# A change to a kernel

A Trainium2 kernel in raw Bass. Each change is traced through the code before it is run; then its result is given, and at the end why.

## The inputs

From the reference program:

~~~python
D_MODEL = 1024
BATCH = 1
SEQ = 256
DEPTH = 2
DEC_BATCH = 8
DEC_SEQ = 4
PAST_LEN = 2048
PAGE_SIZE = 128
N_MIXERS = 2
N_A_LAYERS = (DEPTH + 1) // 2
N_B_LAYERS = DEPTH // 2
D_RNN = D_MODEL
N_RG_BLOCKS = 16
RG_BLOCK = D_RNN // N_RG_BLOCKS
RG_CONV_W = 4
RG_C = 8.0
D_CONV = D_MODEL
CONF_CONV_W = 31
N_KEYS = 128
N_EXPERTS = N_KEYS * N_KEYS
N_RHEADS = 8
D_KEY = 256
D_HALF = D_KEY // 2
TOPK = 16
EXPERT_BLOCK = 128
EPS = 1e-6
kernel_name = 'hawk_conformer_peer_hybrid_step'
~~~

The reference program's inputs, by name, type and shape:

~~~text
x_prompt: float32 [1, 256, 1024]
x_sample: float32 [8, 4, 1024]
state_rglru_h: float32 [1, 8, 1024]
state_rglru_conv: float32 [1, 8, 3, 1024]
state_conformer_conv: float32 [1, 8, 30, 1024]
norm_mix: float32 [2, 1024]
norm_ffn: float32 [2, 1024]
norm_final: float32 [1024]
rg_w_in: float32 [1, 1024, 2048]
rg_conv_w: float32 [1, 4, 1024]
rg_conv_b: float32 [1, 1024]
rg_w_a: float32 [1, 16, 64, 64]
rg_b_a: float32 [1, 1024]
rg_w_i: float32 [1, 16, 64, 64]
rg_b_i: float32 [1, 1024]
rg_lambda: float32 [1, 1024]
rg_w_out: float32 [1, 1024, 1024]
cf_w_pw1: float32 [1, 1024, 2048]
cf_b_pw1: float32 [1, 2048]
cf_dw_w: float32 [1, 31, 1024]
cf_dw_b: float32 [1, 1024]
cf_ln_g: float32 [1, 1024]
cf_ln_b: float32 [1, 1024]
cf_w_pw2: float32 [1, 1024, 1024]
cf_b_pw2: float32 [1, 1024]
peer_w_q: float32 [2, 1024, 2048]
peer_sub_keys: float32 [2, 8, 2, 128, 128]
peer_u: float32 [2, 16384, 1024]
peer_v: float32 [2, 16384, 1024]
~~~

## The kernel

This version passes the check below. Parts that the changes do not touch are left out, as marked.

~~~python
from contextlib import ExitStack
import concourse.bass as bass
from concourse import mybir
ALU = mybir.AluOpType
ACT = mybir.ActivationFunctionType
AX_X = mybir.AxisListType.X
F32 = mybir.dt.float32
F32R = mybir.dt.float32r
BF16 = mybir.dt.bfloat16
U32 = mybir.dt.uint32
P = 128
D = 1024
CH = D // P
TP = 256
NSEQ, SL = 8, 4
# ... lines 16 to 22 stand in the diff
EPS = 1e-6
RG_C = 8.0
LOWEST = -3.0e38
DEPTH = 2
SLOTS = 4
LEAD = 3
# ... lines 29 to 31 left out
IN0, IN_N = 0, 16
OUT0, OUT_N = 16, 8
# ... lines 34 to 51 left out
LAYER = layer_slabs()
SLABS = len(LAYER)
TOTAL = DEPTH * SLABS
PASSES = 5
PASS_HALF = (0, 1, 0, 1, 0)
PASS_ENDS = [max(r for r, s in enumerate(LAYER) if s[0] == "V" and s[3] == p) for p in range(PASSES)]
PASS_STARTS = [min(r for r, s in enumerate(LAYER) if s[0] == "V" and s[3] == p) for p in range(PASSES)]
V_AT = [r for r, s in enumerate(LAYER) if s[0] == "V"]
V_INDEX = {r: i for i, r in enumerate(V_AT)}
# ... lines 61 to 66 stand in the diff
GATES = sum(GCH)
ROUTED = 76
def gate_schedule():
    at = []
    for b in range(4):
        kind = [(s[0], s[2] // HT * 2 + (s[2] % HT >= HS)) if s[0] in "UV" else None for s in LAYER]
        made = max(r for r, k in enumerate(kind) if k == ("U", b))
        first = ROUTED if b == 0 else made + 1
        last = min(r for r, k in enumerate(kind) if k == ("V", b)) - 4
        if b == 1:
            first = min(r for r, k in enumerate(kind) if k == ("V", 0))
        room = [1.5 if LAYER[r][0] == "V" else 2.3 for r in range(first, last + 1)]
        total, done, r = sum(room), 0.0, first - 1
        for c in range(GCH[b]):
            while done <= total * c / GCH[b] and r < last:
                r += 1
                done += room[r - first]
            at.append(r)
    return at
# ... lines 86 to 96 stand in the diff
SCORED = 9
TURN_AT = (72, 74)
EXP_AT = (54, 67, 73)
PICKS_AT = (73, 75)
COLS, _n = {}, 0
for _name, _w in (("norm_mix", 16), ("norm_ffn", 16), ("norm_final", 8), ("rg_conv_w", 32),
                  ("rg_conv_b", 8), ("rg_b_a", 8), ("rg_b_i", 8), ("rg_lambda", 8),
                  ("cf_b_pw1", 16), ("cf_dw_w", CF_W * 8), ("cf_dw_b", 8), ("cf_ln_g", 8),
# ... lines 105 to 110 left out
ZEXT = TP + CF_W - 1 + NSEQ * (SL + CF_W - 1)
ZEXT_S = TP + CF_W - 1
ZROW = SL + CF_W - 1
def build(nc, x0, stream, cols_d, keys_d, blocks_d, cstate_d, y_d, h_d, rgc_d, cfp_d, cfs_d):
    with ExitStack() as ctx:
        def sb(name, shape, dt=F32):
            return ctx.enter_context(nc.sbuf_tensor(name, shape, dt))
        def sem(name):
            return ctx.enter_context(nc.semaphore(name))
        x = sb("x", [P, CH, T])
        act_hi = sb("act_hi", [P, CH, T], F32R)
        act_lo = sb("act_lo", [P, CH, T], F32R)
        land = sb("land", [P, SLOTS, D])
# ... lines 124 to 133 left out
        ones = sb("ones", [P, P])
        rstd = sb("rstd", [P, T])
# ... lines 136 to 139 left out
        h_last = sb("h_last", [P, CH, 1 + NSEQ])
        rg_last = sb("rg_last", [P, CH, 1 + NSEQ, RG_W - 1])
        flat = hidden[:, :, :].rearrange("p a t -> p (a t)")
        def view(base, lo, *dims):
            n = 1
            for d in dims:
                n *= d
            v = base[:, lo:lo + n]
            names = "abcd"[:len(dims)]
            if len(dims) > 1:
                v = v.rearrange(f"p ({' '.join(names)}) -> p {' '.join(names)}",
                                **dict(zip(names, dims)))
            return v
        CT = CH * T
        gate = view(flat, 0, CH, T)
        xc = view(flat, CT, CH, T)
        r_h = view(flat, 2 * CT, CH, T)
        i_g = view(flat, 3 * CT, CH, T)
        a_g = view(flat, 4 * CT, CH, T)
        u_g = view(flat, 5 * CT, CH, T)
        ext = view(flat, 6 * CT, CH, EXT)
        z_ext = view(flat, 0, CH, ZEXT)
# ... lines 162 to 168 stand in the diff
        scores = [view(flat, SCORE_SLOT * T + u * GROUPS * KEYS, (GROUPS, GROUPS, 4)[u], KEYS) for u in range(3)]
        top_v = [view(flat, TOP_SLOT * T + u * GROUPS * TOPK, (GROUPS, GROUPS, 4)[u], TOPK) for u in range(3)]
        top_i = [view(flat, TOP_SLOT * T + TOPS + u * GROUPS * TOPK, (GROUPS, GROUPS, 4)[u], TOPK).bitcast(U32)
                 for u in range(3)]
        A, B, C, E = 0, 2304, 4352, 6400
        work_f = work[:, :]
        work_b = work[:, :].bitcast(BF16)
        sq = view(work_f, A, CH, T)
        keys = view(work_f, B, GROUPS, KEYS)
        blocks = view(work_f, C, 2, CH, P)
# ... lines 179 to 185 stand in the diff
        pos_ab = [view(work_f, E + 256, 2, h, TOPK).bitcast(U32) for h in (HEADS, HEADS, 2)]
        pos_f = [view(work_b, 2 * (E + 512), h, 2, TOPK) for h in (HEADS, HEADS, 2)]
        top_f = [view(work_b, 2 * (E + 640), 2 * h, TOPK, 2) for h in (HEADS, HEADS, 2)]
        hot = [view(work_b, 2 * C, 2 * h, TOPK, TOPK) for h in (HEADS, HEADS, 2)]
        iota_rep = view(work_b, 2 * (E + 896), KEYS, 2)
        picks_b = view(work_b, 2 * (E + 1024), 2, T)
        gate_terms = view(work_b, 2 * (E + 1312), TERMS, T)
        iota_a = view(work_b, 2 * (E + 1744), TOPK, TOPK)
# ... lines 194 to 200 left out
        ps = ctx.enter_context(nc.psum_tensor("ps", [P, 8, 512], F32))
        LIN, NORM, GBANK, ACC = 0, 2, 2, 4
        SMP_BANK = 7
# ... lines 204 to 206 left out
        w_hi_ready = sem("w_hi_ready")
        lo_by_pool = sem("lo_by_pool")
        lo_by_dve = sem("lo_by_dve")
        slab_used = sem("slab_used")
        evacuated = [sem("evacuated_0"), sem("evacuated_1")]
        acc_done = sem("acc_done")
        loaded = sem("loaded")
        loaded_l = sem("loaded_l")
        consts_ready = sem("consts_ready")
        x_updated = sem("x_updated")
        sq_act = sem("sq_act")
        sq_dve = sem("sq_dve")
        summed = sem("summed")
        std_ready = sem("std_ready")
        src_ready = sem("src_ready")
        silu_ready = sem("silu_ready")
        act_hi_ready = sem("act_hi_ready")
# ... lines 224 to 242 left out
        g_hi_ready = sem("g_hi_ready")
        g_lo_ready = sem("g_lo_ready")
        step = sem("step")
        glu_ready = sem("glu_ready")
# ... lines 247 to 252 stand in the diff
        block = ctx.enter_context(nc.Block())
        def pairs(v):
            return v.rearrange("p a (n two) -> p a n two", two=2)
        def per_token(v, shape):
            return v.rearrange("p (a two) -> p a two", two=2).unsqueeze(2).to_broadcast(shape)
        def of_token(v, t):
# ... lines 259 to 271 stand in the diff
        def block_of(r):
            e = LAYER[r][2]
            return 2 * (e // HT) + (e % HT >= HS)
        @block.sync
        def _(sp):
            sp.dma_start(x[:, :, :], x0).then_inc(loaded, 16)
            sp.dma_start(cols[:, :], cols_d).then_inc(loaded, 16)
            for n in range(TOTAL):
                if n >= SLOTS:
                    ready, count = lo_ready(n - SLOTS)
                    sp.wait_ge(ready, count)
                place = n // SLABS * SLABS + LAYER[n % SLABS][1]
                sp.dma_start(land[:, n % SLOTS, :], stream[place]).then_inc(landed[n % SLOTS], 16)
            for c in range(CH):
                sp.wait_ge(src_ready, SRC_FINAL + c + 1)
                sp.dma_start(y_d[:, c, :], sq[:, c, :]).then_inc(stored, 16)
            sp.wait_ge(stored, 16 * (CH + CF_STORES))
            sp.wait_ge(states_out, 32)
        @block.gpsimd
        def _(pool):
            nc.gpsimd.memset(ones[:, :], 1.0).then_inc(consts_ready, 1)
            nc.gpsimd.memset(ident[:, :], 0.0).then_inc(consts_ready, 1)
            nc.gpsimd.memset(blocks, 0.0).then_inc(consts_ready, 1)
            nc.gpsimd.iota(iota[:, :], pattern=[[1, KEYS]], base=0, channel_multiplier=0,
                           allow_small_or_imprecise_dtypes=True).then_inc(consts_ready, 1)
            pool.wait_ge(consts_ready, 4)
            nc.gpsimd.affine_select(out=ident[:, :], in_=ident[:, :], compare_op=ALU.not_equal,
# ... lines 299 to 305 stand in the diff
                                            ALU.subtract).then_inc(lo_by_pool, 1)
        @block.scalar
        def _(act):
            def tap_diagonals(c):
                for k in range(SIDE_TAPS):
                    if c:
# ... lines 312 to 317 stand in the diff
                m = n % SLOTS
                act.wait_ge(landed[m], 16 * (n // SLOTS) + 16)
                if n >= SLOTS:
                    act.wait_ge(slab_used, n - SLOTS + 1)
                nc.scalar.copy(w_hi[:, m, :], land[:, m, :]).then_inc(w_hi_ready, 1)
            def square(c, x_count):
                act.wait_ge(x_updated, x_count)
                nc.scalar.activation(sq[:, c, :], x[:, c, :], ACT.Square).then_inc(sq_act, 1)
            def root(n):
                act.wait_ge(summed, n + 1)
                nc.scalar.activation(rstd[:, :], ps[:, NORM, 0:T], ACT.Sqrt, bias=EPS,
                                     scale=1.0 / D).then_inc(std_ready, 1)
            def publish(ready, base):
                for c in range(CH):
                    act.wait_ge(ready, base + c + 1)
                    nc.scalar.copy(act_hi[:, c, :], sq[:, c, :]).then_inc(act_hi_ready, 1)
            def layer(L):
                base = L * SLABS
                use = L * USES
# ... lines 337 to 343 left out
                if L == 0:
                    for n in range(IN_N):
# ... lines 346 to 348 left out
                        if n < CH:
# ... lines 350 to 353 left out
                            ).then_inc(evacuated[n % 2], 1)
                        else:
                            nc.scalar.activation(gate[:, c, :], ps[:, LIN + n % 2, 0:T],
                                                 ACT.Gelu_apprx_tanh).then_inc(evacuated[n % 2], 1)
                    for c in range(CH):
                        for m, (dst, bias) in enumerate(((r_h, "rg_b_a"), (i_g, "rg_b_i"))):
                            act.wait_ge(block_done, 2 * c + m + 1)
                            nc.scalar.activation(dst[:, c, :], ps[:, NORM + m, 0:T], ACT.Sigmoid,
                                                 bias=col(bias, c)).then_inc(block_read, 1)
                    act.wait_ge(decay_ready, 1)
                    act.wait_ge(block_read, 2 * CH)
                    for c in range(CH):
                        nc.scalar.activation(a_g[:, c, :], r_h[:, c, :], ACT.Exp,
                                             scale=decay[:, 0, c:c + 1]).then_inc(lru_act, 1)
                        nc.scalar.activation(u_g[:, c, :], r_h[:, c, :], ACT.Tanh,
                                             scale=decay[:, 1, c:c + 1]).then_inc(lru_act, 1)
                    for half in range(2):
                        act.wait_ge(lru_dve, half + 1)
                        part = u_g[:, 4 * half:4 * half + 4, :]
                        nc.scalar.activation(part, part, ACT.Sqrt).then_inc(lru_act, 1)
                    publish(src_ready, SRC_LRU)
                else:
                    for n in range(IN_N):
                        split(base + IN0 + n + LEAD)
                        if n % 2:
                            tap_diagonals(n // 2)
                            continue
                        used(IN0 + n)
                        c = n // 2
                        if c >= 2:
# ... lines 384 to 416 stand in the diff
                        act.wait_ge(scored, SCORED * L + u + 1)
                        nc.scalar.copy(scores[u % 2][:, 4 * b:4 * b + 4, :].rearrange("p g k -> p (g k)"),
                                       ps[:, score_bank(u), :]).then_inc(scores_copied, 1)
                    if b == 3:
                        act.wait_ge(scored, SCORED * (L + 1))
                        nc.scalar.copy(scores[2].rearrange("p g k -> p (g k)"),
                                       ps[:, SMP_BANK, :]).then_inc(scores_copied, 1)
                for n in range(Q_N):
                    split(base + Q0 + n + LEAD)
                    if n % 4 == 1 and n > 1:
# ... lines 427 to 432 stand in the diff
                    kind = LAYER[r][0]
                    if r + 1 < SLABS and LAYER[r + 1][0] == "V":
                        v, b = V_INDEX[r + 1], block_of(r + 1)
                        ring = 2 * (v % 2)
                        if v >= 2:
                            act.wait_ge(slab_used, base + V_AT[v - 2] + 1)
                        elif L:
                            act.wait_ge(slab_used, base)
                        act.wait_ge(gated, GATES * L + GATE0[b] + GCH[b])
# ... lines 442 to 447 stand in the diff
                        if r == PICKS_AT[u]:
                            act.wait_ge(picks_turned, 2 * L + u + 1)
                            nc.scalar.copy(picks[:, :, u * P:u * P + P],
                                           ps[:, ACC + u, 0:3 * P].rearrange("p (k t) -> p k t", k=3)
# ... lines 452 to 457 left out
                    if kind == "U":
# ... lines 459 to 467 left out
                        nc.scalar.activation(hidden[:, e % HT, :], ps[:, LIN + U_INDEX[r] % 2, 0:T],
                                             ACT.Gelu_apprx_tanh).then_inc(evacuated[U_INDEX[r] % 2], 1)
            act.wait_ge(consts_ready, 3)
            act.dma_start(keys, keys_d[0]).then_inc(loaded_l, 16)
            for m in range(2):
                for b in range(2):
                    act.dma_start(blocks[64 * b:64 * b + 64, m, :, 64 * b:64 * b + 64],
                                  blocks_d[m, b]).then_inc(loaded_l, 16)
            for n in range(LEAD):
                split(n)
            act.wait_ge(decay_exp, 1)
            nc.scalar.activation(decay[:, 1, :], decay[:, 0, :], ACT.Exp).then_inc(decay_exp, 1)
# ... lines 480 to 499 stand in the diff
            def late_sum(n, early):
                if early:
                    pe.wait_ge(sq_dve, SQ_DVE[n])
                    for c in range(4, CH):
                        sum_chunk(c, c == 4, False)
                else:
                    for c in range(4):
                        pe.wait_ge(sq_act, SQ_ACT[n] - 3 + c)
                        mm = sum_chunk(c, False, c == 3)
                    mm.then_inc(summed, 1)
# ... lines 510 to 513 left out
            def linear(n, bank, read, count, published=None):
                ready, at = lo_ready(n)
                pe.wait_ge(ready, at)
                if count:
                    pe.wait_ge(read, count)
                for c in range(CH):
                    if published is not None:
                        pe.wait_ge(act_lo_ready, published * CH + c + 1)
                    mm = three_terms(ps[:, LIN + bank, 0:T], slice(c * P, c * P + P), n % SLOTS,
                                     act_hi[:, c, :], act_lo[:, c, :], c == 0, c == CH - 1)
                mm.then_inc(slab_used, 1)
            def v_slab(L, r):
                n, p, v = L * SLABS + r, LAYER[r][3], V_INDEX[r]
                first, last = r == PASS_STARTS[p], r == PASS_ENDS[p]
                ring, m = 2 * (v % 2), n % SLOTS
                ready, at = lo_ready(n)
                pe.wait_ge(ready, at)
# ... lines 531 to 535 left out
                if first or last:
                    for c in range(4):
# ... lines 538 to 540 left out
                        mm = term(1, c)
                        if last and c < 3:
                            mm.then_inc(acc_done, 1)
                    mm.then_inc(slab_used, 1)
                else:
                    for ii in range(2):
                        for c in range(4):
                            mm = term(ii, c)
                    mm.then_inc(slab_used, 1)
            def expand(L, b, c):
# ... lines 551 to 556 left out
                for t in range(GTOK[b]):
                    for k in range(TERMS):
                        mm = nc.tensor.matmul(ps[:, GBANK + g % 2, t * n:(t + 1) * n], of_token(j, t),
                                              of_token(terms[k], t), start=(k == 0), stop=(k == TERMS - 1))
                mm.then_inc(expanded, 1)
            def conv_taps(c):
                pe.wait_ge(glu_ready, c + 1)
                if c >= 2:
                    pe.wait_ge(taps_read, c - 1)
                for k in range(SIDE_TAPS):
                    pe.wait_ge(diag_ready, SIDE_TAPS * c + k + 1)
                    nc.tensor.matmul(ps[:, NORM + c % 2, 0:TP], diag[:, k, :], z_ext[:, c, k:k + TP],
                                     start=(k == 0), stop=(k == SIDE_TAPS - 1)).then_inc(tap_added, 1)
            def score(L, b):
                if b == 0:
                    pe.wait_ge(loaded_l, 16 * (5, 7)[L])
                for k in range(2):
                    pe.wait_ge(evacuated[k], L * USES + USE_Q + 2 * b + 2)
                for u in (2 * b, 2 * b + 1):
                    if u >= 5:
                        pe.wait_ge(scores_copied, SCORED * L + u - 4)
                    for g in range(4):
                        mm = nc.tensor.matmul(ps[:, score_bank(u), g * KEYS:(g + 1) * KEYS],
                                              q_t[:, 4 * b + g, (u % 2) * P:(u % 2) * P + P],
                                              keys[:, 4 * b + g, :], start=True, stop=True)
                    mm.then_inc(scored, 1)
                for g in range(4):
                    mm = nc.tensor.matmul(ps[32 * b:32 * b + 32, SMP_BANK, g * KEYS:(g + 1) * KEYS],
                                          q_t[:, 4 * b + g, TP:T], keys[:, 4 * b + g, :], start=True, stop=True)
                if b == 3:
                    mm.then_inc(scored, 1)
            def turn_picks(L, u):
                pe.wait_ge(picks_ready, 3 * L + u + 1)
                pe.wait_ge(scores_copied, SCORED * (L + 1))
                for kind in range(3):
                    mm = nc.tensor.transpose(ps[:, ACC + u, kind * P:kind * P + P], picks_tok[:, u, kind, :],
                                             ident[:, :])
                mm.then_inc(picks_turned, 1)
            def layer(L):
# ... lines 596 to 602 stand in the diff
                    linear(base + IN0 + n, n % 2, evacuated[n % 2], use + USE_IN + n // 2,
# ... lines 604 to 609 stand in the diff
                    pe.wait_ge(loaded_l, 16 * 5)
                    for c in range(CH):
                        pe.wait_ge(conv_done, c + 1)
                        for m in range(2):
                            if c:
                                pe.wait_ge(block_read, 2 * c + m - 1)
# ... lines 616 to 623 stand in the diff
                        linear(base + OUT0 + n, n, evacuated[n], use + USE_Q, PUB_OUT[L] if n == 0 else None)
                    else:
                        linear(base + OUT0 + n, n % 2, x_updated, L * X_ALL + n - 1)
                        pe.wait_ge(sq_act, SQ_ACT[sums] - CH + n - 1)
                        sum_chunk(n - 2, n == 2, False)
                for c in (CH - 2, CH - 1):
                    pe.wait_ge(sq_act, SQ_ACT[sums] - CH + c + 1)
                    mm = sum_chunk(c, False, c == CH - 1)
                mm.then_inc(summed, 1)
# ... lines 633 to 661 left out
        def _(dve):
            steps = [0]
            V = nc.vector
            def did(ins):
                steps[0] += 1
                ins.then_inc(step, 1)
            def settle():
                dve.wait_ge(step, steps[0])
            def invert(n):
                dve.wait_ge(std_ready, n + 1)
                did(V.reciprocal(rstd[:, :], rstd[:, :]))
                settle()
            def normed(n, name, c0):
                invert(n)
                for c in range(CH):
# ... lines 677 to 684 stand in the diff
            def decay_columns():
                lam, s, e = col("rg_lambda", 0, CH), decay[:, 0, :], decay[:, 1, :]
                t = [view(work_f, E + CH * k, CH) for k in range(5)]
                did(V.tensor_scalar(t[0], lam, -1.0, None, ALU.mult))
# ... lines 689 to 691 left out
                V.tensor_scalar(s, t[1], -1.0, None, ALU.mult).then_inc(decay_exp, 1)
# ... lines 693 to 714 left out
                V.tensor_scalar(decay[:, 1, :], t[3], RG_C, None, ALU.mult).then_inc(decay_ready, 1)
            def seqs(v):
                return v.rearrange("p (s w) -> p s w", s=NSEQ)
            def rg_mixer():
                for c in range(CH):
                    dve.wait_ge(evacuated[c % 2], USE_IN + c // 2 + 1)
                    for k in range(RG_W):
# ... lines 722 to 724 left out
                        for n, (dst, src) in enumerate(pairs):
                            if k == 0:
                                ins = V.tensor_scalar(dst, src, w, col("rg_conv_b", c), ALU.mult, ALU.add)
                            else:
                                ins = V.scalar_tensor_tensor(out=dst, in0=src, scalar=w, in1=dst,
                                                             op0=ALU.mult, op1=ALU.add)
                            if k == RG_W - 1 and n == 1:
                                ins.then_inc(conv_done, 1)
# ... lines 733 to 736 left out
                V.tensor_copy(rg_last[:, :, 0, :], ext[:, :, TP:EXT_S]).then_inc(states_ready, 1)
                for c in range(CH):
                    V.tensor_copy(rg_last[:, c, 1:, :],
                                  seqs(ext[:, c, EXT_S:EXT])[:, :, SL:]).then_inc(states_ready, 1)
# ... lines 741 to 745 left out
                for half in range(2):
# ... lines 747 to 750 left out
                    V.scalar_tensor_tensor(out=u_g[:, h4, :], in0=tmp[:, h4, :], scalar=1.0,
                                           in1=u_g[:, h4, :], op0=ALU.add,
                                           op1=ALU.mult).then_inc(lru_dve, 1)
# ... lines 754 to 757 left out
                for half in range(2):
# ... lines 759 to 771 left out
                    if half == 0:
                        dve.wait_ge(evacuated[0], USE_Q)
                        dve.wait_ge(evacuated[1], USE_Q)
                    settle()
                    for c in range(4 * half, 4 * half + 4):
                        V.tensor_tensor(sq[:, c, :], r_h[:, c, :], gate[:, c, :],
                                        ALU.mult).then_inc(src_ready, 1)
                publish(PUB_OUT[0])
                V.tensor_copy(h_last[:, :, 0:1], r_h[:, :, TP - 1:TP]).then_inc(states_ready, 1)
# ... lines 781 to 792 stand in the diff
                    V.scalar_tensor_tensor(out=z_ext[:, c, CF_W - 1:ZEXT_S], in0=ps[:, LIN + 1, 0:TP],
                                           scalar=b, in1=glu_gate[:, c % 2, 0:TP],
                                           op0=ALU.add, op1=ALU.mult).then_inc(glu_ready, 1)
                    V.scalar_tensor_tensor(
# ... lines 797 to 803 stand in the diff
                        "p (k c) -> p c k", c=CH)[:, c, :]
                    zs = z_ext[:, c, ZEXT_S:ZEXT]
# ... lines 806 to 843 stand in the diff
                    bias = 0.0 if L == 0 else col("cf_b_pw2", n)
# ... lines 845 to 851 stand in the diff
                V.tensor_tensor(w_lo[:, k, :], land[:, k, :], w_hi[:, k, :].bitcast(F32),
                                ALU.subtract).then_inc(lo_by_dve, 1)
            def first_level(L, u, g0):
                s, tv, ti = scores[u], top_v[u], top_i[u]
                four = range(g0, g0 + 4)
                for g in four:
                    ins = V.max(tv[:, g, 0:8], s[:, g, :])
                did(ins)
                settle()
                for g in four:
                    V.max_index(ti[:, g, 0:8], tv[:, g, 0:8], s[:, g, :])
                    ins = V.match_replace(s[:, g, :], tv[:, g, 0:8], s[:, g, :], LOWEST)
                did(ins)
                settle()
                for g in four:
                    ins = V.max(tv[:, g, 8:16], s[:, g, :])
                did(ins)
                settle()
                for g in four:
                    ins = V.max_index(ti[:, g, 8:16], tv[:, g, 8:16], s[:, g, :])
                did(ins)
            def second_level(L, u, next_lo):
# ... lines 874 to 880 left out
                ins = V.tensor_tensor(cd.rearrange("p h (a b) -> p h a b", a=TOPK),
                                      tv[:, :, 0, :].unsqueeze(3).to_broadcast([P, H, TOPK, TOPK]),
                                      tv[:, :, 1, :].unsqueeze(2).to_broadcast([P, H, TOPK, TOPK]), ALU.add)
                if u == 2:
                    ins.then_inc(tops_read, 1)
# ... lines 886 to 890 left out
                for part in halves:
                    for h in part:
                        ins = V.max(bs[:, h, 0:8], cd[:, h, :])
# ... lines 894 to 896 left out
                for part in halves:
                    for h in part:
                        ins = V.max_index(ps_[:, h, 0:8], bs[:, h, 0:8], cd[:, h, :])
# ... lines 900 to 913 left out
                V.tensor_tensor(out[:, 2, :].rearrange("p (h k) -> p h k", h=H), bs,
                                bs[:, :, 0:1].to_broadcast([P, H, TOPK]), ALU.subtract).then_inc(best_ready, 1)
# ... lines 916 to 990 left out
            def peer(L):
# ... lines 992 to 1030 left out
                made, applied = 0, 0
                first = lo_next[0] - base - LEAD
                for r in range(first, SLABS):
# ... lines 1034 to 1037 left out
                    if r + 1 < SLABS and LAYER[r + 1][0] == "V":
# ... lines 1039 to 1041 left out
                        V.tensor_tensor(g_lo[:, ring:ring + 2, :], hidden[:, slots_of(r + 1), :],
                                        g_hi[:, ring:ring + 2, :].bitcast(F32),
                                        ALU.subtract).then_inc(g_lo_ready, 1)
# ... lines 1045 to 1051 left out
                    if r == SLABS - 6:
                        dve.wait_ge(x_updated, X_ALL * L + X_OUT + 16)
                        V.tensor_tensor(sq[:, 4:8, :], x[:, 4:8, :], x[:, 4:8, :], ALU.mult).then_inc(sq_dve, 1)
                assert made == applied == GATES
            dve.wait_ge(loaded, 32)
            V.tensor_tensor(sq[:, 4:8, :], x[:, 4:8, :], x[:, 4:8, :], ALU.mult).then_inc(sq_dve, 1)
            did(V.memset(ext[:, :, 0:RG_W - 1], 0.0))
            state = col("state_conv", 0, 192).rearrange("p (c s k) -> p c s k", c=CH, s=NSEQ)
            for c in range(CH):
                did(V.tensor_copy(seqs(ext[:, c, EXT_S:EXT])[:, :, 0:RG_W - 1], state[:, c, :, :]))
            decay_columns()
            normed(SUM_MIX[0], "norm_mix", 0)
            publish(PUB_MIX[0])
            dve.wait_ge(consts_ready, 5)
            did(V.tensor_copy(iota_a, iota[:, 0:TOPK].unsqueeze(2).to_broadcast([P, TOPK, TOPK])))
            settle()
            rg_mixer()
# ... lines 1069 to 1079 stand in the diff
            peer(1)
            normed(SUM_FINAL, "norm_final", 0)
def _columns(v):
    return v.reshape(-1, CH, P).transpose(2, 0, 1).reshape(P, -1)
def _linear_slabs(w):
    return w.reshape(CH, P, -1, P).transpose(2, 1, 0, 3).reshape(-1, P, D)
def _layer_slabs(np, w_in, order, w_out, w_q, u, v):
    w_in = _linear_slabs(w_in)[order]
    u = u.reshape(P, P, CH, P).transpose(0, 3, 2, 1).reshape(2, HT, P, D)
# ... lines 1089 to 1091 left out
def kernel(**inputs):
# ... lines 1093 to 1097 left out
    first = list(range(CH))
# ... lines 1099 to 1137 left out
~~~

## The check

Each version is built for the chip and then run in the instruction-level simulator with its race detector on. The run must end, and the outputs must be finite and agree with the reference within bounds. A version can fail by a data race, a semaphore race, a deadlock, NaN or inf, wrong values, a read of memory that it has not written, or a refusal by the build. The simulator fills memory that was never written with NaN and refuses most reads of bytes that still belong to an earlier tile. The race detector takes semaphore waits and drains, with what follows from them, as order. Queue order serves between TensorE's matmuls and transposes, except in the row-tile case below; on another engine it does not order a compute instruction's write after an earlier compute instruction's read, whatever the distance. It also counts as data races, when nothing orders them, two engines on one PSUM bank and 32-partition quadrant, reads included; two matmuls from different row tiles of one tiling mode into one bank and quadrant; and two Pool instructions in which different Q7 cores both read or both write the same 16 partitions, the cores being counted from each operand's start partition. A wait on an engine's compute instruction covers its earlier compute instructions. Most reads of SBUF or PSUM bytes last written under another tensor's name are refused, padding included.

## Change 1, to the kernel above

~~~diff
--- before.py
+++ after.py
@@ -16,7 +16,7 @@
 TS = NSEQ * SL
 T = TP + TS
 RG_W, CF_W = 4, 31
-SIDE_TAPS = 18
+SIDE_TAPS = 15
 HEADS, KEYS, TOPK = 8, 128, 16
 GROUPS = 2 * HEADS
 PICKS = HEADS * TOPK
@@ -61,6 +61,7 @@
 U_INDEX = {r: i for i, r in enumerate(r for r, s in enumerate(LAYER) if s[0] == "U")}
 PAIRS = len(V_INDEX)
 POOL_END = 46
+BY_POOL = [n % SLABS < POOL_END and not SLABS + LEAD <= n < SLABS + OUT0 for n in range(TOTAL)]
 GTOK = (12, 16, 12, 16)
 GCH = [T // t for t in GTOK]
 GATE0 = [sum(GCH[:b]) for b in range(4)]
@@ -86,11 +87,11 @@
 ONEHOTS_AT = gate_schedule()
 USE_IN, USE_Q, USE_U, USES = 0, 8, 16, 80
 X_OUT, X_ALL = 8, 8 + 4 * PASSES
-SUM_MIX, SUM_FFN, SUM_MEAN, SUM_VAR, SUM_FINAL = (0, 2), (1, 5), 3, 4, 6
-SQ_ACT = {0: 1, 1: 9, 2: 13, 4: 14, 5: 22, 6: 26}
-SQ_DVE = {0: 1, 2: 2, 4: 3, 6: 4}
-SRC_MIX, SRC_LRU, SRC_FFN = (0, 3 * CH), CH, (2 * CH, 4 * CH + 3)
-SRC_CONV, SRC_CENTRED, SRC_SCALED, SRC_FINAL = 4 * CH + 1, 4 * CH + 2, 4 * CH + 3, 5 * CH + 3
+SUM_MIX, SUM_FFN, SUM_PIVOT, SUM_MEAN, SUM_VAR, SUM_FINAL = (0, 2), (1, 6), 3, 4, 5, 7
+SQ_ACT = {0: 1, 1: 9, 2: 13, 5: 21, 6: 29, 7: 33}
+SQ_DVE = {0: 1, 2: 2, 7: 3}
+SRC_MIX, SRC_LRU, SRC_FFN, SRC_FINAL = (0, 3 * CH), CH, (2 * CH, 4 * CH), 5 * CH
+PIVOT = 4
 PUB_MIX, PUB_OUT, PUB_FFN = (0, 3), (1, 4), (2, 5)
 CF_STORES = 1 + CH
 TERMS = 3
@@ -162,7 +163,9 @@
         cv = view(flat, CH * ZEXT, CH, T)
         sq_cf = view(flat, CH * ZEXT + CT, CH, T)
         glu_gate = view(flat, CH * ZEXT + 2 * CT, 2, T)
-        mean = view(flat, CH * ZEXT + 2 * CT + 2 * T, T)
+        pivot = view(flat, CH * ZEXT + 2 * CT + 2 * T, T)
+        mean = view(flat, CH * ZEXT + 2 * CT + 3 * T, T)
+        var = view(flat, CH * ZEXT + 2 * CT + 4 * T, T)
         Q_SLOT, TOP_SLOT, SCORE_SLOT = 16, 44, 48
         q_t = view(flat, Q_SLOT * T, GROUPS, T)
         TOPS = (2 * GROUPS + 4) * TOPK
@@ -179,7 +182,7 @@
         cstate = view(work_f, C, CH, NSEQ, CF_W - 1)
         conv_prod = view(work_f, E, NSEQ, SL, CF_W)
         diag = view(work_f, A, SIDE_TAPS, P)
-        cv_odd = view(work_f, C, TP)
+        cv_side = view(work_f, C, 2, 2, TP)
         cand = [view(work_f, A, h, TOPK * TOPK) for h in (HEADS, HEADS, 2)]
         best = [view(work_f, E, h, TOPK) for h in (HEADS, HEADS, 2)]
         pos = [view(work_f, E + 128, h, TOPK).bitcast(U32) for h in (HEADS, HEADS, 2)]
@@ -247,6 +250,11 @@
         diag_ready = sem("diag_ready")
         tap_added = sem("tap_added")
         taps_read = sem("taps_read")
+        side_ready = sem("side_ready")
+        cv_ready = sem("cv_ready")
+        centred = sem("centred")
+        var_ready = sem("var_ready")
+        scaled = sem("scaled")
         stored = sem("stored")
         states_ready = sem("states_ready")
         states_out = sem("states_out")
@@ -259,13 +267,9 @@
             return v[:, t // 2, :, t % 2]
         def col(name, c, n=1):
             return cols[:, COLS[name] + c:COLS[name] + c + n]
-        def by_pool(n):
-            return n % SLABS < POOL_END
         def lo_ready(n):
-            L, r = n // SLABS, n % SLABS
-            if by_pool(n):
-                return lo_by_pool, POOL_END * L + r + 1
-            return lo_by_dve, (SLABS - POOL_END) * L + r - POOL_END + 1
+            made = BY_POOL[:n + 1].count(BY_POOL[n])
+            return (lo_by_pool if BY_POOL[n] else lo_by_dve), made
         def slots_of(r):
             e = LAYER[r][2] % HT
             return slice(e, e + (1 if LAYER[r][0] == "U" else 2))
@@ -299,7 +303,7 @@
                                     fill=1.0, base=0, pattern=[[-1, P]],
                                     channel_multiplier=1).then_inc(consts_ready, 1)
             for n in range(TOTAL):
-                if by_pool(n):
+                if BY_POOL[n]:
                     k = n % SLOTS
                     pool.wait_ge(w_hi_ready, n + 1)
                     nc.gpsimd.tensor_tensor(w_lo[:, k, :], land[:, k, :], w_hi[:, k, :].bitcast(F32),
@@ -312,6 +316,27 @@
                         act.wait_ge(tap_added, SIDE_TAPS * (c - 1) + k + 1)
                     nc.scalar.activation(diag[:, k, :], ident[:, :], ACT.Copy,
                                          scale=col("cf_dw_w", k * CH + c)).then_inc(diag_ready, 1)
+            def side_taps(c):
+                act.wait_ge(glu_ready, c + 1)
+                if c >= 2:
+                    act.wait_ge(cv_ready, c - 1)
+                for s in range(2):
+                    k = SIDE_TAPS + s
+                    w, src = col("cf_dw_w", k * CH + c), z_ext[:, c, k:k + TP]
+                    if s:
+                        ins = nc.scalar.activation(cv_side[:, c % 2, s, :], src, ACT.Copy, scale=w)
+                    else:
+                        ins = nc.scalar.activation(cv_side[:, c % 2, s, :], src, ACT.Identity, scale=w,
+                                                   bias=col("cf_dw_b", c))
+                ins.then_inc(side_ready, 1)
+            def store_state(n):
+                if n == 0:
+                    act.wait_ge(evacuated[1], USES + USE_Q)
+                    act.dma_start(cfp_d, z_ext[:, :, ZEXT_S - (CF_W - 1):ZEXT_S]).then_inc(stored, 16)
+                elif n <= CH:
+                    c = n - 1
+                    act.dma_start(cfs_d[:, c], z_ext[:, c, ZEXT_S:ZEXT].rearrange(
+                        "p (s w) -> p s w", s=NSEQ)[:, :, SL:]).then_inc(stored, 16)
             def split(n):
                 if n >= TOTAL:
                     return
@@ -384,33 +409,33 @@
                             act.wait_ge(evacuated[1], use + USE_IN + c - 1)
                         nc.scalar.activation(glu_gate[:, c % 2, :], ps[:, LIN, 0:T], ACT.Sigmoid,
                                              bias=col("cf_b_pw1", CH + c)).then_inc(evacuated[0], 1)
-                    act.wait_ge(evacuated[1], use + USE_Q)
-                    act.dma_start(cfp_d, z_ext[:, :, ZEXT_S - (CF_W - 1):ZEXT_S]).then_inc(stored, 16)
+                        if c:
+                            side_taps(c - 1)
+                    side_taps(CH - 1)
+                    act.wait_ge(summed, SUM_PIVOT + 1)
+                    nc.scalar.activation(pivot, ps[:, ACC, 0:T], ACT.Copy,
+                                         scale=1.0 / (PIVOT * P)).then_inc(std_ready, 1)
                     for c in range(CH):
-                        act.dma_start(cfs_d[:, c], z_ext[:, c, ZEXT_S:ZEXT].rearrange(
-                            "p (s w) -> p s w", s=NSEQ)[:, :, SL:]).then_inc(stored, 16)
+                        act.wait_ge(centred, c + 1)
+                        nc.scalar.activation(sq_cf[:, c, :], cv[:, c, :], ACT.Square).then_inc(sq_act, 1)
                     act.wait_ge(summed, SUM_MEAN + 1)
-                    nc.scalar.activation(mean, ps[:, NORM, 0:T], ACT.Copy,
+                    nc.scalar.activation(mean, ps[:, ACC, 0:T], ACT.Copy,
                                          scale=1.0 / D).then_inc(std_ready, 1)
-                    act.wait_ge(src_ready, SRC_CENTRED)
-                    nc.scalar.activation(sq_cf[:, 0:4, :], cv[:, 0:4, :], ACT.Square).then_inc(sq_act, 1)
-                    root(SUM_VAR)
-                    act.wait_ge(src_ready, SRC_SCALED)
+                    act.wait_ge(var_ready, 1)
+                    nc.scalar.activation(rstd[:, :], var, ACT.Sqrt, bias=EPS).then_inc(std_ready, 1)
                     for c in range(CH):
+                        act.wait_ge(scaled, c + 1)
                         nc.scalar.activation(sq[:, c, :], cv[:, c, :], ACT.Silu,
                                              bias=col("cf_ln_b", c),
                                              scale=col("cf_ln_g", c)).then_inc(silu_ready, 1)
-                    publish(silu_ready, 0)
+                        act.wait_ge(silu_ready, c + 1)
+                        nc.scalar.copy(act_hi[:, c, :], sq[:, c, :]).then_inc(act_hi_ready, 1)
                 for n in range(OUT_N):
                     split(base + OUT0 + n + LEAD)
                     if n:
                         square(n - 1, X_ALL * L + n)
                 square(CH - 1, X_ALL * L + X_OUT)
                 root(SUM_FFN[L])
-                if L == 0:
-                    act.wait_ge(states_ready, 3 + CH)
-                    act.dma_start(h_d, h_last[:, :, :]).then_inc(states_out, 16)
-                    act.dma_start(rgc_d, rg_last[:, :, :, :]).then_inc(states_out, 16)
                 publish(src_ready, SRC_FFN[L])
                 def scores_out(b):
                     for u in (2 * b, 2 * b + 1):
@@ -427,6 +452,13 @@
                         scores_out(n // 4 - 1)
                     used(Q0 + n)
                     nc.scalar.copy(q_t[:, n, :], ps[:, LIN + n % 2, 0:T]).then_inc(evacuated[n % 2], 1)
+                    if L == 1:
+                        store_state(n)
+                    elif n == 0:
+                        act.wait_ge(states_ready, 3 + CH)
+                        act.dma_start(h_d, h_last[:, :, :]).then_inc(states_out, 16)
+                    elif n == 2:
+                        act.dma_start(rgc_d, rg_last[:, :, :, :]).then_inc(states_out, 16)
                 if L == 1:
                     act.wait_ge(stored, 16 * CF_STORES)
                 for r in range(UA0, SLABS):
@@ -442,6 +474,9 @@
                         nc.scalar.copy(g_hi[:, ring:ring + 2, :],
                                        hidden[:, slots_of(r + 1), :]).then_inc(g_hi_ready, 1)
                     split(base + r + LEAD)
+                    if r == PASS_STARTS[3] + 24 and L == 0:
+                        act.dma_start(keys, keys_d[1]).then_inc(loaded_l, 16)
+                        act.dma_start(cstate, cstate_d).then_inc(loaded_l, 16)
                     if r == UA0 + 1:
                         scores_out(3)
                     for u in range(2):
@@ -480,20 +515,17 @@
             act.wait_ge(loaded, 32)
             nc.scalar.activation(sq[:, 0:4, :], x[:, 0:4, :], ACT.Square).then_inc(sq_act, 1)
             layer(0)
-            act.dma_start(keys, keys_d[1]).then_inc(loaded_l, 16)
-            act.dma_start(cstate, cstate_d).then_inc(loaded_l, 16)
             layer(1)
             for c in range(4):
                 square(c, X_ALL * DEPTH - 3 + c)
             root(SUM_FINAL)
         @block.tensor
         def _(pe):
-            def column_sum(n, src, waits):
-                for s, v in waits:
-                    pe.wait_ge(s, v)
-                for c in range(CH):
-                    mm = nc.tensor.matmul(ps[:, NORM, 0:T], ones[:, :], src[:, c, :],
-                                          start=(c == 0), stop=(c == CH - 1))
+            def column_sum(src, ready, count, bank, chunks=CH):
+                for c in range(chunks):
+                    pe.wait_ge(ready, count + c + 1)
+                    mm = nc.tensor.matmul(ps[:, bank, 0:T], ones[:, :], src[:, c, :],
+                                          start=(c == 0), stop=(c == chunks - 1))
                 mm.then_inc(summed, 1)
             def sum_chunk(c, start, stop):
                 return nc.tensor.matmul(ps[:, NORM, 0:T], ones[:, :], sq[:, c, :], start=start, stop=stop)
@@ -596,7 +628,11 @@
                 base = L * SLABS
                 use = L * USES
                 if L == 0:
-                    column_sum(SUM_MIX[L], sq, ((sq_act, SQ_ACT[0]), (sq_dve, SQ_DVE[0])))
+                    pe.wait_ge(sq_act, SQ_ACT[0])
+                    pe.wait_ge(sq_dve, SQ_DVE[0])
+                    for c in range(CH):
+                        mm = sum_chunk(c, c == 0, c == CH - 1)
+                    mm.then_inc(summed, 1)
                 else:
                     late_sum(SUM_MIX[L], False)
                 for n in range(IN_N):
@@ -604,6 +640,8 @@
                            PUB_MIX[L] if n == 0 else None)
                     if L == 1 and n % 2 and n > 1:
                         conv_taps(n // 2 - 1)
+                    if L == 1 and n == 2 * PIVOT + 3:
+                        column_sum(cv, cv_ready, 0, ACC, PIVOT)
                 if L == 1:
                     conv_taps(CH - 1)
                 if L == 0:
@@ -616,8 +654,18 @@
                             nc.tensor.matmul(ps[:, NORM + m, 0:T], blocks[:, m, c, :], xc[:, c, :],
                                              start=True, stop=True).then_inc(block_done, 1)
                 else:
-                    column_sum(SUM_MEAN, cv, ((src_ready, SRC_CONV),))
-                    column_sum(SUM_VAR, sq_cf, ((sq_act, SQ_ACT[SUM_VAR]), (sq_dve, SQ_DVE[SUM_VAR])))
+                    for c in range(CH):
+                        pe.wait_ge(centred, c + 1)
+                        if c == 0:
+                            pe.wait_ge(std_ready, SUM_PIVOT + 1)
+                        mm = nc.tensor.matmul(ps[:, ACC, 0:T], ones[:, :], cv[:, c, :],
+                                              start=(c == 0), stop=(c == CH - 1))
+                        if c == CH - 1:
+                            mm.then_inc(summed, 1)
+                        pe.wait_ge(sq_act, SQ_ACT[SUM_VAR] - CH + c + 1)
+                        mm = nc.tensor.matmul(ps[:, ACC + 1, 0:T], ones[:, :], sq_cf[:, c, :],
+                                              start=(c == 0), stop=(c == CH - 1))
+                    mm.then_inc(summed, 1)
                 sums = SUM_FFN[L]
                 for n in range(OUT_N):
                     if n < 2:
@@ -677,8 +725,8 @@
                     V.scalar_tensor_tensor(out=sq[:, c, :], in0=x[:, c, :], scalar=col(name, c0 + c),
                                            in1=rstd[:, :], op0=ALU.mult,
                                            op1=ALU.mult).then_inc(src_ready, 1)
-            def publish(n):
-                for c in range(CH):
+            def publish(n, chunks=range(CH)):
+                for c in chunks:
                     dve.wait_ge(act_hi_ready, n * CH + c + 1)
                     V.tensor_tensor(act_lo[:, c, :], sq[:, c, :], act_hi[:, c, :].bitcast(F32),
                                     ALU.subtract).then_inc(act_lo_ready, 1)
@@ -781,12 +829,8 @@
                 V.tensor_copy(h_last[:, :, 1:],
                               r_h[:, :, TP:T].rearrange("p c (s w) -> p c s w", s=NSEQ)[:, :, :, SL - 1]
                               ).then_inc(states_ready, 1)
-            def add_taps(c):
-                dve.wait_ge(tap_added, SIDE_TAPS * (c + 1))
-                V.tensor_tensor(cv[:, c, 0:TP], ps[:, NORM + c % 2, 0:TP], cv[:, c, 0:TP],
-                                ALU.add).then_inc(taps_read if c < CH - 1 else src_ready, 1)
             def conformer():
-                for c in range(CH):
+                def glu(c):
                     dve.wait_ge(slab_used, SLABS + IN0 + 2 * c + 2)
                     dve.wait_ge(evacuated[0], USES + USE_IN + c + 1)
                     b = col("cf_b_pw1", c)
@@ -797,7 +841,11 @@
                         out=seqs(z_ext[:, c, ZEXT_S:ZEXT])[:, :, CF_W - 1:],
                         in0=seqs(ps[:, LIN + 1, TP:T]), scalar=b, in1=seqs(glu_gate[:, c % 2, TP:T]),
                         op0=ALU.add, op1=ALU.mult).then_inc(evacuated[1], 1)
-                    settle()
+                def tap(c, k, dst, add):
+                    return V.scalar_tensor_tensor(out=dst, in0=z_ext[:, c, k:k + TP],
+                                                  scalar=col("cf_dw_w", k * CH + c), in1=add,
+                                                  op0=ALU.mult, op1=ALU.add)
+                def conv(c):
                     dve.wait_ge(glu_ready, c + 1)
                     dve.wait_ge(evacuated[1], USES + USE_IN + c + 1)
                     wk = cols[:, COLS["cf_dw_w"]:COLS["cf_dw_w"] + CF_W * CH].rearrange(
@@ -806,38 +854,68 @@
                     for t in range(SL):
                         did(V.tensor_tensor(conv_prod[:, :, t, :], seqs(zs)[:, :, t:t + CF_W],
                                             wk.unsqueeze(1).to_broadcast([P, NSEQ, CF_W]), ALU.mult))
-                    sums = [cv[:, c, 0:TP], cv_odd]
-                    for k in range(SIDE_TAPS, CF_W):
-                        src, w = z_ext[:, c, k:k + TP], col("cf_dw_w", k * CH + c)
-                        dst = sums[(k - SIDE_TAPS) % 2]
-                        if k == SIDE_TAPS:
-                            did(V.tensor_scalar(dst, src, w, col("cf_dw_b", c), ALU.mult, ALU.add))
-                        elif k == SIDE_TAPS + 1:
-                            did(V.tensor_scalar(dst, src, w, None, ALU.mult))
-                        else:
+                    products = steps[0]
+                    dve.wait_ge(side_ready, c + 1)
+                    first, second = cv_side[:, c % 2, 0, :], cv_side[:, c % 2, 1, :]
+                    side = range(SIDE_TAPS + 2, SIDE_TAPS + 8)
+                    for k in side:
+                        dst = (first, second)[k % 2]
+                        if k - side[0] >= 2:
                             dve.wait_ge(step, steps[0] - 1)
-                            did(V.scalar_tensor_tensor(out=dst, in0=src, scalar=w, in1=dst,
-                                                       op0=ALU.mult, op1=ALU.add))
-                        if k == CF_W // 2 + SIDE_TAPS // 2:
-                            did(V.tensor_reduce(seqs(cv[:, c, TP:T]), conv_prod, AX_X, ALU.add))
+                        did(tap(c, k, dst, dst))
+                    dve.wait_ge(step, products)
+                    did(V.tensor_reduce(seqs(cv[:, c, TP:T]), conv_prod, AX_X, ALU.add))
+                    split_lo(SLABS + IN0 + 2 * c + 2 + LEAD)
+                    dve.wait_ge(tap_added, SIDE_TAPS * (c + 1))
+                    k = side[-1] + 1
+                    tap(c, k, cv[:, c, 0:TP], ps[:, NORM + c % 2, 0:TP]).then_inc(taps_read, 1)
+                    did(V.tensor_tensor(first, first, second, ALU.add))
+                    did(V.tensor_scalar(cv[:, c, TP:T], cv[:, c, TP:T], col("cf_dw_b", c), None, ALU.add))
+                    dve.wait_ge(taps_read, c + 1)
+                    for k in range(k + 1, CF_W):
+                        dst = (first, cv[:, c, 0:TP])[k % 2]
+                        dve.wait_ge(step, steps[0] - 1)
+                        did(tap(c, k, dst, dst))
                     settle()
-                    did(V.tensor_tensor(sums[0], sums[0], sums[1], ALU.add))
-                    did(V.tensor_scalar(cv[:, c, TP:T], cv[:, c, TP:T], col("cf_dw_b", c), None, ALU.add))
+                    V.tensor_tensor(cv[:, c, 0:TP], cv[:, c, 0:TP], first, ALU.add).then_inc(cv_ready, 1)
+                def centre(c):
+                    dve.wait_ge(std_ready, SUM_PIVOT + 1)
+                    dve.wait_ge(cv_ready, c + 1)
+                    V.tensor_tensor(cv[:, c, :], cv[:, c, :], pivot, ALU.subtract).then_inc(centred, 1)
+                split_lo(SLABS + IN0 + LEAD)
+                split_lo(SLABS + IN0 + 1 + LEAD)
+                glu(0)
+                for c in range(CH):
+                    split_lo(SLABS + IN0 + 2 * c + 3 + LEAD)
+                    if c < CH - 1:
+                        glu(c + 1)
+                    conv(c)
+                    if c > PIVOT:
+                        for k in range(3 * (c - PIVOT - 1), min(3 * (c - PIVOT), c + 1)):
+                            centre(k)
+                for c in range(6, CH):
+                    if 3 * (CH - PIVOT - 1) <= c:
+                        centre(c)
+                dve.wait_ge(std_ready, SUM_MEAN + 1)
+                did(V.tensor_tensor(var, mean, mean, ALU.mult))
+                settle()
+                dve.wait_ge(summed, SUM_VAR + 1)
+                V.scalar_tensor_tensor(out=var, in0=ps[:, ACC + 1, 0:T], scalar=1.0 / D, in1=var,
+                                       op0=ALU.mult, op1=ALU.subtract).then_inc(var_ready, 1)
+                def level(c):
+                    did(V.tensor_tensor(cv[:, c, :], cv[:, c, :], mean, ALU.subtract))
+                dve.wait_ge(centred, CH)
+                level(0)
+                level(1)
+                invert(SUM_VAR)
+                for c in range(CH):
+                    V.tensor_tensor(cv[:, c, :], cv[:, c, :], rstd[:, :], ALU.mult).then_inc(scaled, 1)
+                    if c + 2 < CH:
+                        level(c + 2)
+                    if c >= 2:
+                        publish(PUB_OUT[1], range(c - 2, c - 1))
                     settle()
-                    if c:
-                        add_taps(c - 1)
-                dve.wait_ge(taps_read, CH - 1)
-                add_taps(CH - 1)
-                dve.wait_ge(std_ready, SUM_MEAN + 1)
-                dve.wait_ge(src_ready, SRC_CONV)
-                V.tensor_tensor(cv, cv, mean.unsqueeze(1).to_broadcast([P, CH, T]),
-                                ALU.subtract).then_inc(src_ready, 1)
-                dve.wait_ge(src_ready, SRC_CENTRED)
-                V.tensor_tensor(sq_cf[:, 4:8, :], cv[:, 4:8, :], cv[:, 4:8, :], ALU.mult).then_inc(sq_dve, 1)
-                invert(SUM_VAR)
-                V.tensor_tensor(cv, cv, rstd[:, :].unsqueeze(1).to_broadcast([P, CH, T]),
-                                ALU.mult).then_inc(src_ready, 1)
-                publish(PUB_OUT[1])
+                publish(PUB_OUT[1], range(CH - 2, CH))
             def add_projection(L):
                 for n in range(OUT_N):
                     dve.wait_ge(slab_used, L * SLABS + OUT0 + n + 1)
@@ -845,7 +923,7 @@
                     V.scalar_tensor_tensor(out=x[:, n, :], in0=ps[:, LIN + n % 2, 0:T], scalar=bias,
                                            in1=x[:, n, :], op0=ALU.add, op1=ALU.add).then_inc(x_updated, 1)
             def split_lo(n):
-                if n >= TOTAL or by_pool(n):
+                if n >= TOTAL or BY_POOL[n]:
                     return
                 k = n % SLOTS
                 dve.wait_ge(w_hi_ready, n + 1)
@@ -1069,11 +1147,11 @@
             add_projection(0)
             peer(0)
             did(V.memset(z_ext[:, :, 0:CF_W - 1], 0.0))
+            normed(SUM_MIX[1], "norm_mix", CH)
+            publish(PUB_MIX[1])
             dve.wait_ge(loaded_l, 16 * 7)
             for c in range(CH):
                 did(V.tensor_copy(seqs(z_ext[:, c, ZEXT_S:ZEXT])[:, :, 0:CF_W - 1], cstate[:, c, :, :]))
-            normed(SUM_MIX[1], "norm_mix", CH)
-            publish(PUB_MIX[1])
             settle()
             conformer()
             add_projection(1)
~~~

### Trace

1. The diff, in order.
 - SIDE_TAPS goes from 18 to 15.
 - BY_POOL replaces by_pool, and hands slabs SLABS+3 to SLABS+15 to the DVE. lo_ready now counts BY_POOL.
 - SUM, SQ and SRC constants are renumbered; PIVOT = 4.
 - pivot, mean and var sit at the tail of the conformer view; cv_side at C replaces cv_odd. Five semaphores are added.
 - ACT gains side_taps and store_state. The keys and cstate DMAs move into layer 0 at PASS_STARTS[3]+24.
 - PE's conformer column sums use banks ACC and ACC+1.
 - The DVE conformer is split into glu, conv, centre and level, with split_lo calls inside.
 - normed and publish of layer 1 move before the cstate copies.

2. Sizes. T = 288. diag is 15*128 = 1920 floats at A, short of B = 2304. cv_side is 1024 floats at C = 4352, ending at 5376, before E. ZEXT = 256+30+8*34 = 558, so z_ext is 4464 floats, cv ends at 6768, sq_cf at 9072, glu_gate at 9648, and pivot, mean and var at 10512. These three do not overlap one another.

3. Does cv_side clobber cstate? ACT writes cv_side after `act.wait_ge(glu_ready, c + 1)`. glu(0) follows the `settle()` before `conformer()`, which waits for every cstate copy. That wait orders the two.

4. Does diag clobber sq while publish still reads it? ACT first calls tap_diagonals(0) at n=1, after `used(IN0 + n)` for n=0. PE's linear of that slab waits on act_lo_ready for all eight chunks, so those reads are finished if `used` waits for the slab, as its name suggests; its body is left out.

5. Early keys DMA: ACT has passed `act.wait_ge(scored, SCORED * (L + 1))` at UA0+1, so the PE reads of keys are over. The other users of region C at that point lie partly in left-out lines. Nothing printed contradicts the move.

6. store_state: z_ext ends at 4464, and q_t begins at 16*288 = 4608, so Q evacuations do not touch it. `act.wait_ge(stored, 16 * CF_STORES)` still precedes the U writes to hidden. This closes.

7. The new split ownership. lo_ready returns a count: `made = BY_POOL[:n + 1].count(BY_POOL[n])`. It is right only if the DVE makes its slabs in ascending order. Let K be the number made by the DVE in layer 0 (SLABS − 46). Slab SLABS+3 then needs lo_by_dve at K+1, +4 needs K+2, +5 needs K+3, +6 needs K+4.

8. In which order does the DVE issue them? Before the loop, `split_lo(SLABS + IN0 + LEAD)` is +3 and the next is +4. glu(0) follows. At c=0 the loop head is `split_lo(SLABS + IN0 + 2 * c + 3 + LEAD)`, that is +6. Then glu(1). Then conv(0) runs `split_lo(SLABS + IN0 + 2 * c + 2 + LEAD)`, that is +5. At c=1 the order is +8, then +7; at c=4 it is +14, then +13. At c=5 the head is +16, which BY_POOL gives to Pool and split_lo skips; conv makes +15. So the order is 3, 4, 6, 5, 8, 7, and so on.

9. Does this deadlock? split_lo(+6) waits for w_hi_ready SLABS+7. ACT makes that at n=3, after sigmoid 1 and side_taps(0), which needs only glu(0). The split also needs slab +2 used, whose low part comes from Pool. Landing +6 needs lo_ready(+2), also Pool's. At c=1, +8 needs slab +4 used and landing behind lo_ready(+4) = K+2, already reached. A middle trip, c=3, needs slab +8 used, with count K+6; by then K+8 has been made. The chain moves on.

10. Does another wait save slab +5 on PE? linear(+5) executes `pe.wait_ge(ready, at)` with K+3, which the completion of +6 meets. Its other wait is evacuated[1] at use+2, incremented by glu(1). glu(1) is issued after split_lo(+6) and before conv(0). conv_taps(0) comes earlier, after linear(3), and waits on glu_ready and diag_ready, not on split_lo(+5). So PE may read w_lo in slot (SLABS+5)%4 with no wait covering the DVE write of +5. In conv(0) that write stands behind the products, side taps and a reduction, so the stale low part of slab +1 is still there when PE is released.

11. SP has the same hole. For slab +9 it waits `ready, count = lo_ready(n - SLOTS)`, again K+3, then loads over the land slot that split_lo(+5) still has to read. The same pairs recur at +7, +9, +11 and +13.

12. Is it a semaphore race instead? All lo_by_dve increments come from the DVE, each queued in one fixed order. The count is met by the wrong slab, yet determinately, so the unordered item is memory.

13. The remaining places. PE in ACC waits `std_ready, SUM_PIVOT + 1` before overwriting the pivot sum. var reads ACC+1 after summed SUM_VAR+1. cv_side reuse waits cv_ready c−1. centre(k) for c=5 takes 0..2, c=6 takes 3..5, c=7 takes 6 and 7 (bound 8). The last loop, from 6 to 7, needs 9 <= c and adds none, so eight are centred. In conv(0) the tap into cv is waited on through taps_read. None of these comes earlier than the slab fault.

14. Weighing: the swapped offsets make a counted wait pass one slab early on every schedule, leaving w_lo and land accesses unordered. Stale low parts would change values only slightly, and the detector should meet the w_lo or land conflict first. The forecast is a data race.

Verdict before the run: it fails with a data race (chance of passing: 4 in 100).

### Result

The version failed with a data race.

~~~text
RaceCondition: Single-core race (core 0)
READ(land) without proper synchronization with prior op WRITE(land) that updates landed_1 to 1232, but this READ only waited on landed_1 >= 1216. The prior op is SDMA packets on HWDGE queue of SP (qSPDynamicHW) engines 0,1,2,3,4,5,6,7,8,9,10,11,12,13,14,15 (#307 on engine 0).
Prior Instruction I-661 :  SP DMACopy wait:S[lo_by_dve]>=253 out=[dt.float32@land_set+1024:[[4096, 128], [1, 1024]]] in=[dt.float32@stream_dram_set+39976960:[[1024, 128], [1, 1024]]] queue=qSPDynamicHW mode=Copy oob_is_err=True cce_op=AluOpType.bypass single_packet=False ant_dge_precooked=True  update:S[landed_1]+=16
Current Instruction I-30949 : DVE TensorTensor wait:S[w_hi_ready]>=302 out=[dt.float32r@w_lo_set+1024:[[4096, 128], [1, 1024]]] in=[dt.float32@land_set+1024:[[4096, 128], [1, 1024]], dt.float32@w_hi_set+1024:[[4096, 128], [1, 1024]]] op=AluOpType.subtract  update:S[lo_by_dve]++1
~~~

## Trying a fix

Steps 8 and 11 found this: SP's `lo_by_dve>=253` is K+3 for slab SLABS+5, met by SLABS+6, while `I-30949` still reads `land`. Ascending calls are needed. Two later slips are mended too: `centre` awaits a pivot that needs `glu(7)`; `first` is overwritten unsettled.

~~~diff
--- before.py
+++ after.py
@@ -866,5 +866,6 @@
                     dve.wait_ge(step, products)
                     did(V.tensor_reduce(seqs(cv[:, c, TP:T]), conv_prod, AX_X, ALU.add))
-                    split_lo(SLABS + IN0 + 2 * c + 2 + LEAD)
+                    split_lo(SLABS + IN0 + 2 * c + 3 + LEAD)
+                    settle()
                     dve.wait_ge(tap_added, SIDE_TAPS * (c + 1))
                     k = side[-1] + 1
@@ -887,13 +888,13 @@
                 glu(0)
                 for c in range(CH):
-                    split_lo(SLABS + IN0 + 2 * c + 3 + LEAD)
+                    split_lo(SLABS + IN0 + 2 * c + 2 + LEAD)
                     if c < CH - 1:
                         glu(c + 1)
                     conv(c)
-                    if c > PIVOT:
-                        for k in range(3 * (c - PIVOT - 1), min(3 * (c - PIVOT), c + 1)):
+                    if c > PIVOT + 1:
+                        for k in range(3 * (c - PIVOT - 2), 3 * (c - PIVOT - 1)):
                             centre(k)
                 for c in range(6, CH):
-                    if 3 * (CH - PIVOT - 1) <= c:
+                    if 3 * (CH - PIVOT - 2) <= c:
                         centre(c)
                 dve.wait_ge(std_ready, SUM_MEAN + 1)
~~~

The DVE now makes SLABS+3 to SLABS+15 in order, so each count names its slab. Centring 0..2 moves behind `conv(6)`, 3..5 behind `conv(7)`, and 6 and 7 to the tail; `glu(7)` then precedes the pivot wait, avoiding a deadlock at c=5. `settle()` orders taps 21 and 22 before the fold. Each new wait is met by work already issued. The left-out `lo_next` lines are the main remaining risk. Chance of passing: 77 in 100.

The patched version passed the check.

The pass confirms the three mends together: split order, centring a trip later, and `settle()`; none was tested alone, and the patched version was not run on a chip. The patch cures the fault. It gives up centring chunks 0 to 2 at c=5; the pivot copy could instead move before `side_taps(CH - 1)` on ACT. `settle()` also holds back the PSUM tap, which does not touch `first`, so it could follow that tap.

## Why change 1 failed

The rule comes from the code: `lo_ready` counts increments, so a count stands for a given slab where the splits are issued in rising slab number. In the kernel before the change, Pool split these slabs in rising `n`.

The second rule: a wait may not depend on something the same engine issues later. At c=5 `centre(0)` waits for the pivot copy, which ACT issues after `side_taps(CH - 1)`, and that needs `glu(7)`, issued at c=6.

A chip is harmed too. The Trainium skill's architecture overview says engines synchronize only through semaphores, so land may be overwritten and PE may read old `w_lo` (not run).

The trace in hindsight. Steps 8 and 11 decided it. Step 10's PE hazard follows from the same count but is not in the message.

Step 13 is false in "so eight are centred": by the printed code none is, because `centre(0)` at c=5 closes a cycle of waits. That deadlock was missed by the trace and masked by the race; the failing version was not run past the race, and the patched version removes both.

Step 13 also passes over `did(V.tensor_tensor(first, first, second, ALU.add))` in `conv`, which in the failing version reads the results of the last two side taps with no wait on `step`; the added `settle()` supplies that wait (not run alone). The same holds for the `tensor_scalar` after it, which reads the `tensor_reduce` result in `cv[:, c, TP:T]` with no wait on `step`; the same `settle()` covers it.

Step 4 leaned on the left-out body of `used`, step 5 on left-out users of region C. The result settles the semaphore-race doubt of step 12.

To carry over. When a slab's readiness is computed as a count of earlier increments and work moves to another engine or is reordered on one, list that engine's issue order trip by trip and check that it rises with the slab number. Also check that no wait placed in an early trip depends on something a later trip of the same engine issues.
